# A change to a kernel

A Trainium2 kernel in raw Bass. Each change is traced through the code before it is run; then its result is given, and at the end why.

## The inputs

From the reference program:

~~~python
D_MODEL = 1024
BATCH = 1
SEQ = 2048
DEPTH = 2
N_A_LAYERS = DEPTH // 2
N_B_LAYERS = DEPTH - N_A_LAYERS
A_HEADS = 8
A_DK = 128
A_DV = 128
A_QK = A_HEADS * A_DK
A_V = A_HEADS * A_DV
A_CONV = 4
A_CONV_CH = 2 * A_QK + A_V
A_CHUNK = 64
A_IN = 2 * A_QK + 2 * A_V + 2 * A_HEADS
B_HEADS = 16
B_DH = 64
B_W = B_HEADS * B_DH
B_BLOCK = 128
B_IN = 2 * B_W
KV_IN = 2 * B_W + B_HEADS
NORM_EPS = 1e-6
kernel_name = "yoco_gdn_fox_sandwich_adaln"
_drawn_inputs = setup_inputs
def setup_inputs(seed: int = 0) -> dict:
    key = jax.random.key(seed)
    ks = iter(jax.random.split(key, 40))
    D = D_MODEL
    na, nb = N_A_LAYERS, N_B_LAYERS
    def nrm(shape, scale):
        return scale * jax.random.normal(next(ks), shape, jnp.float32)
    x = nrm((BATCH, SEQ, D), 1.0)
    c = nrm((BATCH, D), 1.0)
    a_mod_w = nrm((na, D, 3 * D), 0.5 * D ** -0.5)
    a_mod_b = nrm((na, 3 * D), 0.02)
    a_pre_g = 1.0 + nrm((na, D), 0.05)
    a_post_g = 1.0 + nrm((na, D), 0.05)
    a_w_in = nrm((na, D, A_IN), D ** -0.5)
    a_conv_w = nrm((na, A_CONV, A_CONV_CH), A_CONV ** -0.5)
    a_a_log = jnp.log(jax.random.uniform(next(ks), (na, A_HEADS), jnp.float32, 1.0, 16.0))
    dt = jnp.exp(jax.random.uniform(next(ks), (na, A_HEADS), jnp.float32, math.log(1e-3), math.log(0.1)))
    a_dt_bias = dt + jnp.log(-jnp.expm1(-dt))
    a_o_gain = 1.0 + nrm((na, A_DV), 0.05)
    a_w_out = nrm((na, A_V, D), A_V ** -0.5)
    kv_mod_w = nrm((D, 2 * D), 0.5 * D ** -0.5)
    kv_mod_b = nrm((2 * D,), 0.02)
    kv_norm_g = 1.0 + nrm((D,), 0.05)
    kv_w = jnp.concatenate([nrm((D, 2 * B_W), D ** -0.5), nrm((D, B_HEADS), 0.1 * D ** -0.5)], axis=1)
    kv_b_f = jax.random.uniform(next(ks), (B_HEADS,), jnp.float32, 1.0, 6.0)
    b_mod_w = nrm((nb, D, 3 * D), 0.5 * D ** -0.5)
    b_mod_b = nrm((nb, 3 * D), 0.02)
    b_pre_g = 1.0 + nrm((nb, D), 0.05)
    b_post_g = 1.0 + nrm((nb, D), 0.05)
    b_w_in = nrm((nb, D, B_IN), D ** -0.5)
    b_w_out = nrm((nb, B_W, D), B_W ** -0.5)
    return {"x": x, "c": c,
            "a_mod_w": a_mod_w, "a_mod_b": a_mod_b, "a_pre_g": a_pre_g, "a_post_g": a_post_g,
            "a_w_in": a_w_in, "a_conv_w": a_conv_w, "a_a_log": a_a_log, "a_dt_bias": a_dt_bias,
            "a_o_gain": a_o_gain, "a_w_out": a_w_out,
            "kv_mod_w": kv_mod_w, "kv_mod_b": kv_mod_b, "kv_norm_g": kv_norm_g, "kv_w": kv_w,
            "kv_b_f": kv_b_f,
            "b_mod_w": b_mod_w, "b_mod_b": b_mod_b, "b_pre_g": b_pre_g, "b_post_g": b_post_g,
            "b_w_in": b_w_in, "b_w_out": b_w_out}
def setup_inputs(seed=0):
    import zlib
    import numpy as np
    out = dict(_drawn_inputs(seed))
    spreads = {}
    factors = {'a_post_g': 3.306,
     'a_o_gain': 3.317,
     'kv_mod_b': 3.79,
     'kv_norm_g': 4.288,
     'b_mod_b': 2.873,
     'b_pre_g': 3.5,
     'b_post_g': 3.694}
    for name, (base, spread) in spreads.items():
        noise = np.random.default_rng([zlib.crc32(name.encode()), seed]).standard_normal(out[name].shape)
        drawn = base * np.exp(spread * noise) if base else spread * noise
        out[name] = __import__('jax').numpy.asarray(drawn.astype(out[name].dtype))
    for name, factor in factors.items():
        out[name] = (out[name] * factor).astype(out[name].dtype)
    return out
~~~

## The kernel

This version passes the check below. Parts that the changes do not touch are left out, as marked.

~~~python
import itertools
from collections import namedtuple
import math
from contextlib import ExitStack
import concourse.bass as bass
from concourse import mybir
F32 = mybir.dt.float32
F32R = mybir.dt.float32r
BF16 = mybir.dt.bfloat16
U8 = mybir.dt.uint8
ALU = mybir.AluOpType
ACT = mybir.ActivationFunctionType
AX = mybir.AxisListType
P = 128
D = 1024
KC = D // P
SEQ = 2048
BLK = 512
NB = SEQ // BLK
NT = SEQ // P
AH = 8
# ... lines 22 to 39 left out
    def sem(self, name):
        self.sems.append(self.nc.alloc_semaphore(f"{self.name}_{name}"))
        return self.sems[-1]
# ... lines 43 to 52 left out
        self.eng, self.sem, self.base, self.n = eng, sem, 0, 0
# ... lines 54 to 58 left out
    def wait(self):
        self.eng.wait_ge(self.sem, self.base + self.n)
# ... lines 61 to 69 left out
        ins = nc.tensor.matmul(out, w_low[:, k], h_high[:, k], start=False, stop=k == KC - 1)
    return ins
class Mark:
    def __init__(self, st, name, per=1):
        self.sem, self.per = st.sem(name), per
    def done(self, ins):
        return ins.then_inc(self.sem, 1)
    def wait(self, eng, rnd, part=0):
        if rnd >= 0:
            eng.wait_ge(self.sem, rnd * self.per + part + 1)
HG = AH // 2
NC = SEQ // P
SB = 32
# ... lines 83 to 92 left out
def deltanet_projection(nc, x, c_cols, mods, s_mod, a_pre_g, a_w_in, a_conv_w, gate_cols, s_qkv, s_z, s_abT, s_G, s_cols, s_qh, s_PT, s_D,
                        s_X, s_B5, s_B6, s_r, following):
    QK, V = 2 * AH, AH
    QW, QS = D // 4, P // 4
    TILES = QK + 2 * V
    FIRST = QK + 2
# ... lines 99 to 102 left out
    def kind(T):
        return "qk" if T < QK else "v" if T < QK + V else "z"
    def step(T, n):
        return (T - FIRST) * NB + n
    with Stage(nc, "pa") as st:
        delta = following(st.beside("dr"))
        with nc.sbuf_tensor("pa_w_mod", [P, KC, 2 * D], F32) as w_mod:
# ... lines 110 to 113 left out
        csil, ss, rstd, hcols = st.sb("csil", [P, KC]), st.sb("ss", [P, NT]), st.sb("rstd", [P, NT]), st.sb("hcols", [P, 3, KC])
# ... lines 115 to 117 left out
        ones, ident = st.sb("ones", [P, P]), st.sb("ident", [P, P])
        eps, lnscale, hcol = st.sb("eps", [P, 1]), st.sb("lnscale", [P, 1]), st.sb("hcol", [P, 3])
        gbuf = [st.sb(f"gb{s}", [P, AH, P]) for s in range(2)]
        PT = st.sb("PT", [P, AH, P])
        Bd, X, prod = st.sb("Bd", [P, SB, SB]), st.sb("X", [P, SB, SB]), st.sb("prod", [P, 15 * 16])
        nn = st.sb("nn", [P, 2, NC, AH])
        qk = sil[:, :].rearrange("p (t j) -> p t j", j=P)
        E, B = (sq[:, k * AH * P:(k + 1) * AH * P].rearrange("p (h j) -> p h j", j=P) for k in range(2))
        wab = prod[:, 0:2 * AH * KC].rearrange("p (k f) -> p k f", k=KC)
        araw, braw, atmp, btmp, G, negg, nbeta, beta = (gbuf[1][:, k] for k in range(8))
        mod_bias, mod_row = (acc[:, k * 2 * QW:(k + 1) * 2 * QW].rearrange("p (j f) -> p j f", f=QW) for k in range(2))
        rows = [acc, sil]
        flat_tile = lambda t: t[:, :, :].rearrange("p a b -> p (a b)")
# ... lines 131 to 137 stand in the diff
        mod_sum, mod_cols = y[:, 0:2], [y[:, :, 2 * j:2 * j + 2] for j in range(2)]
        taps_in, w_first, w_in, ab_in = (st.sem(n) for n in ("taps_in", "w_first", "w_in", "ab_in"))
        consts_set, ident_ok, dve_set, w_split, ab_split = (st.sem(n) for n in ("consts_set", "ident_ok", "dve_set", "w_split", "ab_split"))
        ab_full, ab_free, ab_stored, abT_in = (st.sem(n) for n in ("ab_full", "ab_free", "ab_stored", "abT_in"))
        bank_full, bank_free = Mark(st, "bank_full", NB), Mark(st, "bank_free", NB)
        convolved, silu_done, squared, summed, rooted, scaled = (Mark(st, n) for n in (
            "convolved", "silu_done", "squared", "summed", "rooted", "scaled"))
        stored, late_stored = [st.pool_sem(f"stored{s}") for s in range(2)], st.pool_sem("late_stored")
        dve_step, act_step = st.sem("dve_step"), st.sem("act_step")
        gates_dve, gates_act, turned, nn_ok, g_stored, cols_stored = (st.sem(n) for n in (
            "gates_dve", "gates_act", "turned", "nn_ok", "g_stored", "cols_stored"))
        qk_in, pt_stored, d_stored, m_stored, bd_in, x_stored, solve = (st.sem(n) for n in (
            "qk_in", "pt_stored", "d_stored", "m_stored", "bd_in", "x_stored", "solve"))
        gb_in, qh_stored = ([st.sem(f"{n}{s}") for s in range(2)] for n in ("gb_in", "qh_stored"))
        abs_ok, e_ok, eg_ok, qh_ok = Mark(st, "abs_ok"), Mark(st, "e_ok", 2), Mark(st, "eg_ok", 2), Mark(st, "qh_ok", 2)
        gram_ok, qkg_ok, b_ok, pt_ok, masked = (Mark(st, n, 2) for n in ("gram_ok", "qkg_ok", "b_ok", "pt_ok", "masked"))
        xt_ok, begun_half, begun = Mark(st, "xt_ok"), Mark(st, "begun_half"), Mark(st, "begun")
        c_in, c_ready, gain_in, bias_in, row_ok, turned_cols, cols_ok = (st.sem(n) for n in (
            "c_in", "c_ready", "gain_in", "bias_in", "row_ok", "turned_cols", "cols_ok"))
        x_in = [st.sem(f"x_in{s}") for s in range(len(xs))]
        wm_in = [st.sem(f"wm_in{s}") for s in range(len(W_PIECES) - 1)]
# ... lines 159 to 166 stand in the diff
        first_w, first_b = mods[0][:2]
        later = mods[2:]
        def projected(eng):
            bank_full.wait(eng, TILES - 1, NB - 1)
        def mod_summed_at(T):
            return (T - 3) // 2 if T % 2 and 3 <= T < 3 + 2 * len(later) else None
        def weights(i):
            return a_w_in[:, 2 * i * P:2 * (i + 1) * P].rearrange("(k p) f -> p k f", p=P)
        @block.sync
        def _(sp):
            def load_x(i):
                if i >= len(xs):
                    sp.wait_ge(turned_x, KC * (i // 4 - 1))
                sp.dma_start(xs[i % len(xs)], x[i * P:(i + 1) * P, :]).then_inc(x_in[i % len(xs)], 16)
            def load_mod(m):
                w, b, j = later[m // KC]
                sp.dma_start(mw[m % len(mw)], w[m % KC * P:(m % KC + 1) * P, j * D:(j + 1) * D]).then_inc(mw_in[m % len(mw)], 16)
            def store_mod(p):
                sp.wait_ge(mod_copied, p + 1)
                sp.dma_start(s_mod[0, (p + 2) * D:(p + 3) * D].rearrange("(q f) -> q f", f=QW), mrow[0:P:QS]).then_inc(mod_stored, 16)
            sp.dma_start(csil[:, :], c_cols).then_inc(c_in, 16)
            for i in range(4):
                load_x(i)
            for n in range(2):
                sp.dma_start(mod_bias[0:P:QS, n], first_b[n * D:(n + 1) * D].rearrange("(q f) -> q f", f=QW)).then_inc(bias_in, 16)
            sp.dma_start(hcols[:, 0], a_pre_g).then_inc(gain_in, 16)
            for s, (a, b) in enumerate(itertools.pairwise(W_PIECES)):
                sp.dma_start(w_mod[:, a:b], first_w[a * P:b * P, 0:2 * D].rearrange("(k p) f -> p k f", p=P)).then_inc(wm_in[s], 16)
            sp.dma_start(wab, a_w_in[:, 4 * D:4 * D + 2 * AH].rearrange("(k p) f -> p k f", p=P)).then_inc(ab_in, 16)
            sp.dma_start(wraw[:, :, :], weights(0)).then_inc(w_first, 16)
            for i in range(4, 8):
                load_x(i)
            for i in range(8, NT):
                load_x(i)
            sp.dma_start(taps[:, :, :], a_conv_w).then_inc(taps_in, 16)
            sp.dma_start(hcol[:, 0:2], gate_cols).then_inc(abT_in, 16)
            sp.wait_ge(ab_free, NB)
            sp.dma_start(s_abT, acc[0:2 * AH, :]).then_inc(ab_stored, 16)
            sp.wait_ge(turned_x, NB * KC)
            for m in range(KC * len(later)):
# ... lines 207 to 213 stand in the diff
            for n, t in enumerate((araw, braw)):
                sp.dma_start(t, s_abT[n * AH:(n + 1) * AH].rearrange("h (c j) -> c h j", j=P)).then_inc(abT_in, 16)
            store_mod(len(later) - 1)
            sp.wait_ge(mod_stored, 16 * len(later))
            def load_qk(c):
                if c:
                    qkg_ok.wait(sp, c - 1, 1)
                    qh_ok.wait(sp, c - 1, 1)
                sp.dma_start(qk, s_qkv[c, :, 0:2 * AH]).then_inc(qk_in, 16)
            def load_gb(c):
                if c >= 2:
                    sp.wait_ge(qh_stored[c % 2], 16 * (c // 2))
                sp.dma_start(gbuf[c % 2][:, :, :], s_G[c].unsqueeze(0).to_broadcast([P, AH, P])).then_inc(gb_in[c % 2], 16)
# ... lines 227 to 234 left out
            def load_batch(b):
# ... lines 236 to 238 left out
                sp.dma_start(Bd[:, :, :], s_D[b].rearrange("b c h i j -> (b c h) i j")).then_inc(bd_in, 16)
            def store_batch(b):
                xt_ok.wait(sp, b)
                for blk in range(4):
                    sp.dma_start(s_X[blk, :, 4 * b:4 * b + 4].rearrange("i c h j -> (c h) i j"),
                                 Bd[blk * SB:(blk + 1) * SB]).then_inc(x_stored, 16)
            sp.wait_ge(gates_dve, 7)
            sp.dma_start(s_G.rearrange("c h j -> (c h) j"), G).then_inc(g_stored, 16)
            for s in range(2):
                sp.wait_ge(stored[s], 16 * QK // 2)
# ... lines 249 to 282 left out
            sp.wait_ge(late_stored, 16 * (TILES - QK))
            delta.sync(sp, lambda: store_batch(BATCHES - 1), lambda: sp.wait_ge(x_stored, 64 * BATCHES))
        @block.gpsimd
        def _(pool):
# ... lines 287 to 300 left out
                for q in range(2):
                    pt_ok.wait(pool, c, q)
                    x = PT[:, group(q)]
                    masked.done(g.affine_select(out=x, in_=x, compare_op=ALU.is_ge, fill=0.0, base=0, pattern=[[0, HG], [1, P]],
                                                channel_multiplier=-1))
            def begin_batch(b):
                pool.wait_ge(bd_in, 16 * (b + 1))
                xt_ok.wait(pool, b - 1)
                begun_half.done(g.affine_select(out=X[:, :, :], in_=Bd[:, :, :], compare_op=ALU.is_gt, fill=0.0, base=0,
                                                pattern=[[1, SB], [-1, SB]], channel_multiplier=0))
                begun_half.wait(pool, b)
# ... lines 312 to 328 stand in the diff
                pool.dma_start(s_qkv[:, :, T].rearrange("c p j -> p c j"), chunk_major(rows[T % 2][:, :])).then_inc(stored[T % 2], 16)
            for T in range(QK, TILES + 1):
                for n in range(NB):
                    if n == 0 and T > QK and kind(T - 1) == "z":
                        bank_free.wait(pool, T - 1, NB - 1)
                        pool.dma_start(s_z[:, :, T - 1 - QK - V].rearrange("c p j -> p c j"), chunk_major(ybuf[:, 3:])).then_inc(late_stored, 16)
                    if n == 2 and T > QK and kind(T - 1) == "v":
                        silu_done.wait(pool, T - 1)
                        pool.dma_start(s_qkv[:, :, T - 1].rearrange("c p j -> p c j"), chunk_major(acc[:, :])).then_inc(late_stored, 16)
                    q = step(T, n)
                    if q >= -1 and q % 3 == 2 and (q + 1) // 3 < NC:
# ... lines 340 to 344 left out
                    if (T, n) == (TILES - 1, 2):
# ... lines 346 to 350 left out
                        pool.wait_ge(w_split, TILES)
# ... lines 352 to 355 left out
        def _(pe):
# ... lines 357 to 364 left out
            def turn(m):
# ... lines 366 to 369 left out
                for t in range(4):
                    ins = nc.tensor.transpose(norm[:, m % 4, t * P:(t + 1) * P], xs[(4 * n + t) % len(xs)][:, k * P:(k + 1) * P], ident[:, :])
                ins.then_inc(turned_x, 1)
            def modulation():
                pe.wait_ge(c_ready, 1)
                for k in range(KC):
                    if k in W_PIECES:
                        pe.wait_ge(wm_in[W_PIECES.index(k)], 16)
                    for j in range(2):
                        for at in range(4):
                            ins = nc.tensor.matmul(mod_sum[at * QS:at * QS + 1, j, 0:QW], csil[:, k:k + 1],
                                                   w_mod[:, k, j * D + at * QW:j * D + (at + 1) * QW], start=k == 0, stop=k == KC - 1)
                ins.then_inc(summed_mod, 1)
                pe.wait_ge(row_ok, 4)
                for j in range(2):
                    for k in range(KC):
                        at = k // 2 * QS
# ... lines 387 to 420 left out
                        for m in range((n + 1) * KC, (n + 1) * KC + 4):
                            turn(m)
                    ins = pass_of(n, 0, k)
                bank_full.done(ins)
                if n + 1 < NB:
                    for m in range((n + 1) * KC + 4, (n + 2) * KC):
                        turn(m)
            for T in range(TILES):
                if T:
                    pe.wait_ge(w_split, T + 1)
                for n in range(NB):
# ... lines 432 to 442 stand in the diff
                        squared.wait(pe, T - 1)
                        for m in range(NB):
                            ins = nc.tensor.matmul(norm[m * QS:(m + 1) * QS, 2], ones[:, 0:QS], sq[:, m * BLK:(m + 1) * BLK],
                                                   start=True, stop=True)
                        summed.done(ins)
                    if n == NB - 1 and mod_summed_at(T) is not None:
                        pe.wait_ge(mod_copied, mod_summed_at(T) + 1)
                    if T == QK + 1 and n == 0:
                        pe.wait_ge(gates_dve, 13)
                        rooted.wait(pe, QK - 1)
                        for m, x in enumerate((negg, nbeta, beta, nbeg, ekg, egl)):
                            ins = nc.tensor.transpose(norm[:, m // 4, (m % 4) * P:(m % 4 + 1) * P], x, ident[:, :])
# ... lines 455 to 463 left out
            bank_free.wait(pe, TILES - 1, NB - 1)
            delta.tensor(pe)
        @block.vector
        def _(dve):
            v = nc.vector
            steps = Steps(dve, dve_step)
            v.memset(ones[:, :], 1.0).then_inc(consts_set, 1)
# ... lines 471 to 481 left out
            def split_next(T):
                if T + 2 < TILES:
                    dve.wait_ge(w_in, 16 * ((T + 2) // 2))
                    split(T % 2, wraw[:, :, (T % 2) * P:(T % 2 + 1) * P], w_split)
            def convolve(T):
                to = rows[T % 2] if T < QK else acc
                if T >= QK:
                    silu_done.wait(dve, T - 1)
                if 2 <= T <= QK:
# ... lines 491 to 494 left out
                if T > QK:
                    dve.wait_ge(late_stored, 16 * (T - QK))
                for j in range(4):
                    x, w = ybuf[:, j:j + SEQ], taps[:, T, j:j + 1]
                    if j == 0:
                        steps.did(v.tensor_scalar(to[:, :], x, w, None, ALU.mult))
                        continue
                    steps.wait()
                    ins = v.scalar_tensor_tensor(to[:, :], x, w, to[:, :], ALU.mult, ALU.add)
                    steps.did(ins) if j < 3 else convolved.done(ins)
            def scale(T):
                dve.wait_ge(r_in, 16 * (T + 1))
                scaled.done(v.tensor_tensor(rows[T % 2][:, :], rows[T % 2][:, :], sq[:, :], ALU.mult))
            def later_mod(T):
# ... lines 509 to 520 stand in the diff
                gates.did(v.tensor_scalar(araw, araw, hcol[:, 1:2], None, ALU.add))
                gates.wait()
                gates.did(v.scalar_tensor_tensor(atmp, araw, -1.0, araw, ALU.mult, ALU.max))
                gates.did(v.scalar_tensor_tensor(btmp, braw, -1.0, braw, ALU.mult, ALU.max))
            def gates_second():
                dve.wait_ge(gates_act, 5)
                gates.did(v.scalar_tensor_tensor(atmp, araw, 0.0, atmp, ALU.max, ALU.add))
                gates.wait()
                gates.did(v.tensor_scalar(atmp, atmp, hcol[:, 2:3], -1.0, ALU.mult, ALU.mult))
                gates.wait()
                gates.did(v.scalar_tensor_tensor(btmp, braw, 0.0, btmp, ALU.min, ALU.subtract))
                gates.did(v.tensor_tensor_scan(G, ones[:, :], atmp, 0.0, ALU.mult, ALU.add))
                gates.wait()
                last = G[:, P - 1:P]
                gates.did(v.tensor_scalar(negg, G, -1.0, None, ALU.mult))
# ... lines 536 to 546 stand in the diff
            def decayed(c):
                if c:
                    dve.wait_ge(d_stored, 64 * c)
                    dve.wait_ge(m_stored, 48 * c)
                for g in range(2):
                    gram_ok.wait(dve, c, g)
                    e_ok.wait(dve, c, g)
                    for hd in heads(g):
                        ins = v.scalar_tensor_tensor(B[:, hd], at_head(psG, g, hd), nn[:, 1, c, hd:hd + 1], E[:, hd], ALU.mult, ALU.mult)
                    b_ok.done(ins)
                if c:
# ... lines 558 to 564 left out
            def eliminate(m):
# ... lines 566 to 569 left out
                solved.did(v.tensor_tensor(t, Bd[:, m + 1:SB, m:m + 1].to_broadcast([P, n, m]),
                                           X[:, m:m + 1, 0:m].to_broadcast([P, n, m]), ALU.mult))
                solved.wait()
                solved.did(v.tensor_tensor(X[:, m + 1:SB, 0:m], X[:, m + 1:SB, 0:m], t, ALU.add))
            def solve_part(b, part):
# ... lines 575 to 579 left out
                if part == len(cuts) - 2:
                    solved.wait()
                    xt_ok.done(v.tensor_copy(Bd[:, :, :], X[:, :, :].rearrange("p i j -> p j i")))
# ... lines 583 to 585 left out
            def scale_x(n):
                dve.wait_ge(rooted_x, n + 1)
                for i in range(4 * n, 4 * (n + 1)):
                    v.tensor_scalar(xs[i % len(xs)], xs[i % len(xs)], rstd[:, i:i + 1], None, ALU.mult).then_inc(scaled_x, 1)
            def mod_columns():
                dve.wait_ge(summed_mod, 1)
                dve.wait_ge(bias_in, 32)
                for at in range(0, P, QS):
                    v.tensor_tensor(mod_row[at:at + 1], mod_sum[at:at + 1, :, 0:QW], mod_bias[at:at + 1], ALU.add).then_inc(row_ok, 1)
# ... lines 595 to 599 left out
                v.scalar_tensor_tensor(scale, mod_cols[1], 1.0, gain, ALU.add, ALU.mult).then_inc(cols_ok, 1)
# ... lines 601 to 608 left out
            scale_x(0)
            mod_columns()
            make(0)
            dve.wait_ge(w_first, 16)
            split(0, wraw[:, :, 0:P], w_split)
            for n in range(1, NB):
                scale_x(n)
                make(n)
            dve.wait_ge(ab_full, NB)
            split(1, wraw[:, :, P:2 * P], w_split)
            for T in range(TILES + 1):
# ... lines 620 to 637 stand in the diff
                        decayed(q // 3)
                    if (T, n) == (TILES - 2, 2):
                        dve.wait_ge(d_stored, 64 * NC)
                        dve.wait_ge(m_stored, 48 * NC)
                        delta.vector_first(dve)
                    for at, b in SOLVE_AT.items():
                        if at <= q < at + (4 if b < BATCHES - 1 else 3):
                            solve_part(b, q - at)
                    if (T, n) == (TILES - 2, 2):
                        delta.vector_second(dve)
            projected(dve)
            delta.vector(dve, solve_rest)
        @block.scalar
        def _(act):
            a = nc.scalar
            steps = Steps(act, act_step)
            gates = Steps(act, gates_act)
            def gates_first():
                act.wait_ge(abT_in, 48)
                gates.did(a.activation(hcol[:, 2:3], hcol[:, 0:1], ACT.Exp))
# ... lines 658 to 665 stand in the diff
                    gates.did(a.activation(x, x, ACT.Exp))
            def decays(c):
                s = c % 2
                act.wait_ge(gb_in[s], 16 * (c // 2 + 1))
                if c == 0:
                    act.wait_ge(nn_ok, 1)
                    for t in range(2):
                        act.wait_ge(stored[t], 16 * QK // 2)
                pt_ok.wait(act, c - 1, 1)
                for hd in range(AH):
                    ins = a.activation(E[:, hd], gbuf[s][:, hd], ACT.Abs, bias=nn[:, 0, c, hd:hd + 1])
# ... lines 677 to 682 left out
            def square_x(i):
                act.wait_ge(x_in[i % len(xs)], 16 * (i // len(xs) + 1))
                if i:
                    act.wait_ge(squared_x, i)
                a.activation(junk, xs[i % len(xs)], ACT.Square, accum_out=ss[:, i:i + 1]).then_inc(squared_x, 1)
            def root_x(n):
                at = slice(4 * n, 4 * (n + 1))
                act.wait_ge(squared_x, 4 * (n + 1))
                a.activation(ss[:, at], ss[:, at], ACT.Ln, bias=eps[:, :], scale=1.0 / D).then_inc(logged_x, 1)
                act.wait_ge(logged_x, n + 1)
                a.activation(rstd[:, at], ss[:, at], ACT.Exp, scale=-0.5).then_inc(rooted_x, 1)
            def modulate(n):
                for m in range(n * KC, (n + 1) * KC):
# ... lines 696 to 699 left out
                    a.activation(hs[m % 4], norm[:, m % 4], ACT.Identity, scale=hcols[:, 1, k:k + 1], bias=hcols[:, 2, k:k + 1])\
# ... lines 701 to 709 left out
            a.activation(csil[:, :], csil[:, :], ACT.Silu).then_inc(c_ready, 1)
# ... lines 711 to 715 left out
            act.wait_ge(cols_ok, 2)
            for n in range(NB):
                modulate(n)
                keep_ab(n)
            for T in range(TILES):
                for n in range(NB):
                    bank_full.wait(act, T, n)
                    if n == 0:
                        if kind(T) != "z" or T == QK + V:
                            convolved.wait(act, T - 1)
# ... lines 726 to 738 stand in the diff
                        summed.wait(act, T - 1)
                        steps.did(a.activation(sq[:, 0:BLK], norm[:, 2], ACT.Ln, bias=eps[:, :]))
                        steps.wait()
                        rooted.done(a.activation(sq[:, 0:BLK], sq[:, 0:BLK], ACT.Exp, scale=-0.5))
                        rooted.wait(act, T - 1)
                        act.dma_start(s_r, sq[0:P:QS, 0:BLK]).then_inc(r_stored, 16)
# ... lines 745 to 750 stand in the diff
                        row = rows[T % 2][:, :]
                        silu_done.done(a.activation(row, row, ACT.Silu))
                        silu_done.wait(act, T)
                        scaled.wait(act, T - 1)
# ... lines 755 to 762 stand in the diff
    def __init__(self, nc, ctx, name, s_uT, w_out):
        self.w = ctx.enter_context(nc.sbuf_tensor(f"{name}_wraw", [P, KC, D], F32))
        self.u = ctx.enter_context(nc.sbuf_tensor(f"{name}_u", [P, 2, KC, P], F32))
        self.w_in = [nc.alloc_semaphore(f"{name}_w_in{k}") for k in range(KC)]
        self.u_in = [nc.alloc_semaphore(f"{name}_u_first{s}") for s in range(2)]
        self.s_uT, self.w_out = s_uT, w_out
    def load_weights(self, sp, k):
        sp.dma_start(self.w[:, k], self.w_out[k * P:(k + 1) * P, :]).then_inc(self.w_in[k], 16)
    def load_activations(self, sp, s):
        sp.dma_start(self.u[:, s], self.s_uT.rearrange("(k p) t -> p k t", p=P)[:, :, s * P:(s + 1) * P]).then_inc(self.u_in[s], 16)
Delta = namedtuple("Delta", "sync_first sync_second sync gpsimd_first gpsimd tensor_first tensor vector_first vector_second vector scalar fetched")
def delta_rule(nc, st, s_qkv, s_z, s_cols, s_qh, s_PT, s_X, s_B5, s_B6, o_gain, s_uT, w_out):
    C = P
    with st.ctx:
# ... lines 777 to 788 left out
        ident, ones = st.sb("ident", [P, P]), st.sb("ones", [P, P])
# ... lines 790 to 883 left out
        def spread(to, of, mask, n):
            return nc.gpsimd.tensor_tensor(to.rearrange("p q (b j) -> p q b j", b=n), of.unsqueeze(2).to_broadcast([P, of.shape[1], n, P // n]),
                                           mask.unsqueeze(1).to_broadcast([P, of.shape[1], n, P // n]), ALU.mult)
# ... lines 887 to 990 left out
        def norms(pe, c, f):
            for g in range(2):
                sq_ok.wait(pe, c, g)
                if g and f is not None:
                    l6_out.wait(pe, f)
                norm_ok.done(mm(psF[:, g], ones[:, :], flat(sq, g), start=True, stop=True))
# ... lines 997 to 1002 left out
        def tensor(pe):
            pe.wait_ge(dve_set, 4)
            for c in range(NC):
                f = c + 1 if c + 1 < NC else None
                state_products(pe, c)
                if f is not None:
                    first_merge(pe, f, c)
                solve(pe, c)
                if f is not None:
                    second_merge(pe, f, c)
                state_and_out(pe, c)
                if f is not None:
# ... lines 1015 to 1021 left out
        def vector_first(dve):
            v = nc.vector
            v.memset(ones[:, :], 1.0)
# ... lines 1025 to 1036 left out
        def vector(dve, beside):
# ... lines 1038 to 1040 left out
            def residual(c, g):
# ... lines 1042 to 1044 left out
                for h in heads(g):
                    ins = stt(R[:, h], at_head(psA, g, h), cols[:, NBEG, c, h:h + 1], bv[c % 2][:, h], ALU.mult, ALU.add)
# ... lines 1047 to 1067 left out
            def update(c, g):
                st_ok.wait(dve, c, g)
                for h in heads(g):
                    ins = stt(S[:, h], S[:, h], cols[:, EGL, c, h:h + 1], at_head(psA, g, h), ALU.mult, ALU.add)
# ... lines 1072 to 1104 left out
            for c in range(NC):
# ... lines 1106 to 1113 left out
                if f is not None:
# ... lines 1115 to 1117 left out
                if f is not None:
# ... lines 1119 to 1124 left out
        def scalar(act):
# ... lines 1126 to 1170 left out
            for c in range(NC):
                f = c + 1 if c + 1 < NC else None
                if f is not None:
# ... lines 1174 to 1176 left out
                if f is not None:
# ... lines 1178 to 1181 left out
                if f is not None:
# ... lines 1183 to 1186 left out
def projections_and_attention(nc, s_xnT, s_mod, kv_gain, kv_w, kv_b_f, b_gain, b_w, s_K, s_V, s_F, s_Q, s_ZT, s_u2T,
# ... lines 1188 to 1191 left out
    SHIFT_KV, SCALE_KV, SHIFT_B, SCALE_B = 3 * D, 4 * D, 5 * D, 6 * D
# ... lines 1193 to 1231 left out
    with Stage(nc, "at") as st:
        with nc.sbuf_tensor("at_front", [P, 2, KC, BLK], F32), nc.sbuf_tensor("at_late", [P, 8, D], F32) as late:
            pass
        with nc.sbuf_tensor("at_w1_raw", [P, KC, D], F32) as w1_raw, nc.sbuf_tensor("at_u1_raw", [P, 2, KC, P], F32) as u1_raw, \
                nc.sbuf_tensor("at_post1", [P, D], F32) as post1:
# ... lines 1237 to 1241 left out
        with nc.sbuf_tensor("at_probs", [P, 2, 2, 2, BLK], F32) as probs, nc.sbuf_tensor("at_plain", [P, KC, BLK], F32) as plain:
# ... lines 1243 to 1252 left out
        ident, ident_b, ones = st.sb("ident", [P, P]), st.sb("ident_b", [P, P], BF16), st.sb("ones", [P, P])
# ... lines 1254 to 1258 left out
        gate1, ss1 = st.sb("gate1", [P, D]), st.sb("ss1", [P, 4, 1])
# ... lines 1260 to 1263 left out
        V = [x[:, 0:SEQ].rearrange("p (k d) -> p k d", d=P) for x in spare]
# ... lines 1265 to 1273 left out
        xt, xo, rows, junk = late[:, 0:2], late[:, 2:4], late[:, 4:6], late[:, 6]
# ... lines 1275 to 1327 left out
        def weights(g):
            kind, j = GROUPS[g]
            w = kv_w if kind in "kv" else b_w
            at = (0 if kind in "kq" else D) + j * BLK
# ... lines 1332 to 1355 left out
        def _(pool):
# ... lines 1357 to 1359 left out
            pool.dma_start(wg[:, :, :], kv_w[:, 2 * D:2 * D + BH].rearrange("(k p) f -> p k f", p=P)).then_inc(wg_in, 16)
# ... lines 1361 to 1366 left out
            g_.memset(ones[:, :], 1.0).then_inc(bits_set, 1)
# ... lines 1368 to 1388 left out
            def add_up(R):
                u, n = UNIT_OF[R], ADDED[R] - ADDS[R]
                (_, _, off_a), (_, _, off_b) = tiles(R)
                xs, to = probs[:, R % 2, :, 1], sum_g[:, u % 2]
                if R == START[u]:
                    total_ok.wait(pool, u - 2)
                    if off_b:
                        probs_ok.wait(pool, 4 * R + 1)
                        g_summed.done(g_.tensor_copy(to[:, 0:off_b], xs[:, 0, 0:off_b]))
                    probs_ok.wait(pool, 4 * R + 3)
                    g_summed.done(g_.tensor_tensor(to[:, off_b:BLK], xs[:, 0, off_b:BLK], xs[:, 1, off_b:BLK], ALU.add))
                else:
                    for t, off in ((0, off_a), (1, off_b)):
                        probs_ok.wait(pool, 4 * R + 2 * t + 1)
                        g_summed.wait(pool, n + t - 1)
                        g_summed.done(g_.tensor_tensor(to[:, off:BLK], to[:, off:BLK], xs[:, t, off:BLK], ALU.add))
# ... lines 1405 to 1415 left out
        def load_one(sp, p, n):
            for to, of in zip((K1, Q1), sources(p, n)):
                sp.dma_start(to[p % 2][0:DH, :, columns(n)].bitcast(F32), of[1]).then_inc(one_in[p % 2][n], 16)
# ... lines 1419 to 1421 left out
        def load_two(sp, p, n):
            s, at, pair = p % 2, columns(n), slice(p * 2 * P, (p + 1) * 2 * P)
            queries = sources(p, n)[1]
            for to, of in ((K2[s][:, :, at].bitcast(F32), s_K[pair, at].rearrange("(h p) t -> p h t", p=P)),
                           (Q2[s][0:DH, :, at].bitcast(F32), queries[1]), (Q2[s][DH:P, :, at].bitcast(F32), queries[0])):
                sp.dma_start(to, of).then_inc(two_in[s][n], 16)
# ... lines 1428 to 1437 left out
        def load_values(sp, p, n):
            s, at = p % 2, columns(n)
            for to, of in ((V[s][:, n * NQ:(n + 1) * NQ], s_V[at, p * P:(p + 1) * P].rearrange("(k t) d -> t k d", t=P)),
                           (Z[s][:, at], s_ZT[p * P:(p + 1) * P, at])):
                sp.dma_start(to, of).then_inc(values_in[s][n], 16)
        @block.sync
        def _(sp):
            def load_columns(gain, scale_at, shift_at, scale, shift):
                sp.dma_start(cols[:, scale], gain).then_inc(cols_in[scale], 16)
                for to, at in ((acc[:, scale * KC:(scale + 1) * KC], scale_at), (cols[:, shift], shift_at)):
                    sp.dma_start(to, s_mod[0, at:at + D].rearrange("(k p) -> p k", p=P),
# ... lines 1449 to 1497 left out
            sp.dma_start(gate1[:, :], s_mod[:, gate1_at:gate1_at + D].to_broadcast([P, D])).then_inc(rows1_in, 16)
            sp.dma_start(post1[:, :], post1_g.to_broadcast([P, D])).then_inc(rows1_in, 16)
# ... lines 1500 to 1558 left out
            for u, (p, qb) in enumerate(UNITS):
# ... lines 1560 to 1573 left out
                if u == len(UNITS) - 2:
                    logits_ok.wait(sp, 4 * ROUNDS - 1)
                    sp.dma_start(rows[:, 0], s_mod[:, gate_at:gate_at + D].to_broadcast([P, D])).then_inc(rows_in, 16)
                    sp.dma_start(rows[:, 1], post_g.to_broadcast([P, D])).then_inc(rows_in, 16)
# ... lines 1578 to 1592 left out
        def _(pe):
# ... lines 1594 to 1619 left out
            def gate_tile():
# ... lines 1621 to 1623 left out
                for k in range(KC):
                    for h in (h_high, h_low):
                        for n in range(NB):
                            ins = mm(Y[F_BLOCK % NB][n * SB:(n + 1) * SB], wg_scaled[:, k], h[:, PHYS[n], k].bitcast(F32),
                                     start=k == 0 and h is h_high, stop=k == KC - 1 and h is h_low)
                bank_full.done(ins)
            def bias(g):
# ... lines 1631 to 1635 left out
                if GROUPS[g][0] == "v":
                    ins = mm(total, ones[:, :], acc[:, :], start=True, stop=True)
                else:
                    for t in range(TPG):
                        ins = mm(total[:, t:t + 1], acc[:, t * P:(t + 1) * P], ones[:, 0:1], start=True, stop=True)
                bias_ok.done(ins)
            def gate_bias():
                pe.wait_ge(acc_f_step, 2)
                for n in range(NB):
                    ins = mm(total[n * SB:(n + 1) * SB, 8:9], acc_f[:, :], ones[:, 0:1], start=True, stop=True)
# ... lines 1646 to 1698 left out
            def sum_tiles(u, turned):
# ... lines 1700 to 1702 left out
                for h, x in enumerate((sum_v, sum_g)):
                    ins = mm(total[h * DH:(h + 1) * DH], ones[:, 0:DH], x[:, u % 2], start=True, stop=True)
# ... lines 1705 to 1815 left out
        def _(dve):
# ... lines 1817 to 1824 left out
            def make_columns(scale):
                dve.wait_ge(cols_in[scale], 48)
                raw = acc[:, scale * KC:(scale + 1) * KC]
                cols_ok.done(stt(cols[:, scale], raw, 1.0, cols[:, scale], ALU.add, ALU.mult))
# ... lines 1829 to 1834 left out
            def accumulate(g):
# ... lines 1836 to 1840 left out
                for k in range(KC):
                    x, by = wraw[:, k], shift_of(g)[:, k:k + 1]
                    if k:
                        acc_step.wait(dve, g * (KC - 1) + k - 1)
                        ins = stt(acc[:, :], x, by, acc[:, :], ALU.mult, ALU.add)
# ... lines 1846 to 1848 left out
            def gate_weights():
                dve.wait_ge(wg_in, 16)
                dve.wait_ge(masks_set, 1)
                wide = lambda x: x.unsqueeze(2).to_broadcast([P, KC, BH])
# ... lines 1853 to 1856 left out
                v.tensor_reduce(acc_f[:, 0:BH], shifted.rearrange("p k f -> p f k"), AX.X, ALU.add).then_inc(acc_f_step, 1)
# ... lines 1858 to 1860 left out
            def softplus():
# ... lines 1862 to 1866 left out
                gate_dve.done(v.tensor_reduce(sum_f[:, :], fe[:, :], AX.X, ALU.add))
            def cumulate():
                gate_act.wait(dve, 3)
                gate_dve.done(v.tensor_tensor_scan(fx[:, :], ones[:, 0:1].to_broadcast([P, BLK]), fe[:, :], 0.0, ALU.mult, ALU.add))
                gate_dve.wait(dve, 5)
                gate_dve.done(v.tensor_scalar(fx[:, :], fx[:, :], fcol[:, 1:2], None, ALU.add))
# ... lines 1873 to 1876 left out
            def low(x):
# ... lines 1878 to 1881 left out
                dve_freed.done(stt(parts[:, NB + at], Y[b % NB], bcol[:, g % 2, t:t + 1], parts[:, at].bitcast(F32), ALU.add, ALU.subtract))
            def value(x):
# ... lines 1884 to 1888 left out
                dve_freed.done(v.tensor_tensor(parts[:, n].bitcast(F32), Y[b % NB], row[:, :], ALU.add))
# ... lines 1890 to 1915 left out
            def finish1(c):
# ... lines 1917 to 1926 left out
                out1_ok.done(v.tensor_tensor(xo1[:, s], xo1[:, s], xt1[:, s], ALU.add))
# ... lines 1928 to 2001 left out
            def first_two(R):
                u = UNIT_OF[R]
                off = tiles(R)[1][2]
                xs, to = probs[:, R % 2, :, 0], sum_v[:, u % 2]
                total_ok.wait(dve, u - 2)
                if off:
                    probs_ok.wait(dve, 4 * R)
                    v_summed.done(v.tensor_copy(to[:, 0:off], xs[:, 0, 0:off]))
                probs_ok.wait(dve, 4 * R + 2)
                v_summed.done(v.tensor_tensor(to[:, off:BLK], xs[:, 0, off:BLK], xs[:, 1, off:BLK], ALU.add))
            def add_up(R, t):
# ... lines 2013 to 2016 left out
                to = sum_v[:, u % 2, off:BLK]
                v_summed.done(v.tensor_tensor(to, to, probs[:, R % 2, t, 0, off:BLK], ALU.add))
# ... lines 2019 to 2040 left out
            def finish(c):
# ... lines 2042 to 2050 left out
                out_ok.done(v.tensor_tensor(xo[:, s], xo[:, s], xt[:, s], ALU.add))
# ... lines 2052 to 2080 left out
        def _(act):
# ... lines 2082 to 2162 left out
            def root(c):
# ... lines 2164 to 2166 left out
                squared.done(a.activation(junk, y[s], ACT.Square, accum_out=ss[:, s]))
                squared.wait(act, c)
                logged_y.done(a.activation(ss[:, s], ss[:, s], ACT.Ln, bias=eps[:, :], scale=1.0 / D))
# ... lines 2170 to 2174 left out
            def root1(r, of, c):
# ... lines 2176 to 2178 left out
                logged1.done(a.activation(ss1[:, col], ss1[:, col], ACT.Ln, bias=eps[:, :], scale=1.0 / D))
# ... lines 2180 to 2251 left out
def build(nc, a, out):
    dram = lambda name, shape, dt=F32: nc.dram_tensor(name, shape, dt).ap()
    s_mod = dram("s_mod", (1, 8 * D))
    mods = [(w, b, j) for w, b in ((a["a_mod_w"][0], a["a_mod_b"][0]), (a["kv_mod_w"], a["kv_mod_b"]), (a["b_mod_w"][0], a["b_mod_b"][0]))
            for j in range(w.shape[1] // D)]
# ... lines 2257 to 2261 left out
    s_uT = dram("s_uT", (D, SEQ))
# ... lines 2263 to 2265 left out
    s_x1, s_xnT1 = dram("s_x1", (SEQ, D)), dram("s_xnT", (D, SEQ))
    s_K, s_V, s_F = dram("s_K", (BH * P, SEQ)), dram("s_V", (SEQ, D)), dram("s_Fp", (BH, 2, SEQ))
    s_Q, s_ZT, s_u2T = dram("s_Q", (BH * P, SEQ)), dram("s_ZT", (D, SEQ)), dram("s_u2T", (D, SEQ))
    projections_and_attention(nc, s_xnT1, s_mod, a["kv_norm_cols"], a["kv_w"], a["kv_b_f_col"], a["b_pre_cols"], a["b_w_in"][0],
                              s_K, s_V, s_F, s_Q, s_ZT, s_u2T, a["b_w_out"][0], 7 * D, a["b_post_g"], s_x1, out[0],
                              fetched, s_uT, 2 * D, a["a_post_g"], a["x"][0])
def kernel(**inputs):
# ... lines 2273 to 2289 left out
    out = nc.dram_tensor("out_0_dram", (1, SEQ, D), F32, kind="ExternalOutput").ap()
# ... lines 2291 to 2293 left out
~~~

## The check

Each version is built for the chip and then run in the instruction-level simulator with its race detector on. The run must end, and the outputs must be finite and agree with the reference within bounds. A version can fail by a data race, a semaphore race, a deadlock, NaN or inf, wrong values, a read of memory that it has not written, or a refusal by the build. The simulator fills memory that was never written with NaN and refuses most reads of bytes that still belong to an earlier tile.

## Change 1, to the kernel above

~~~diff
--- before.py
+++ after.py
@@ -131,7 +131,8 @@
         xs = [ybuf[:, 3:3 + D], ybuf[:, 3 + D:3 + 2 * D], flat_tile(gbuf[0]), flat_tile(gbuf[1]), flat_tile(PT), flat_tile(X),
               sil[:, 0:D], sil[:, D:2 * D]]
         hs = [sq[:, m * BLK:(m + 1) * BLK] for m in range(4)]
-        junk, mw, macc, mrow = flat_tile(Bd), (xs[2], xs[3], xs[5]), xs[4], flat_tile(Bd)[:, 0:QW]
+        junk, mw, macc = flat_tile(Bd), (xs[2], xs[3], xs[5]), (xs[4], flat_tile(Bd))
+        mrow = nn[:, :, :, :].rearrange("p k c h -> p (k c h)")
         cols, nbeg, ekg, egl = PT[:, 0:4], PT[:, 4], PT[:, 5], PT[:, 6]
         y, norm = st.ps("y", [P, NB, BLK]), st.ps("norm", [P, NB, BLK])
         psG, psQ = norm[:, 0:2], norm[:, 2:4]
@@ -159,8 +160,8 @@
         squared_x, logged_x, rooted_x, scaled_x, turned_x, h_scaled, h_rounded, h_made = (st.sem(n) for n in (
             "squared_x", "logged_x", "rooted_x", "scaled_x", "turned_x", "h_scaled", "h_rounded", "h_made"))
         mw_in = [st.sem(f"mw_in{s}") for s in range(len(mw))]
-        mb_in, mod_step, mod_summed, mod_copied, mod_stored = (st.sem(n) for n in (
-            "mb_in", "mod_step", "mod_summed", "mod_copied", "mod_stored"))
+        mb_in = [st.sem(f"mb_in{s}") for s in range(2)]
+        mod_step, mod_summed, mod_copied, mod_stored = (st.sem(n) for n in ("mod_step", "mod_summed", "mod_copied", "mod_stored"))
         mod_zero, summed_mod = (st.sem(n) for n in ("mod_zero", "summed_mod"))
         r_stored, r_in = (st.sem(n) for n in ("r_stored", "r_in"))
         block = st.block()
@@ -207,7 +208,7 @@
                 if m >= len(mw):
                     sp.wait_ge(mod_step, m - len(mw) + 1)
                 load_mod(m)
-                if m % KC == 1 and m > KC:
+                if m % KC == 4 and m > KC:
                     store_mod(m // KC - 1)
             sp.wait_ge(mod_step, KC * len(later))
             sp.wait_ge(ab_stored, 16)
@@ -312,17 +313,18 @@
                 begun.done(g.affine_select(out=X[:, :, :], in_=X[:, :, :], compare_op=ALU.not_equal, fill=1.0, base=0,
                                            pattern=[[1, SB], [-1, SB]], channel_multiplier=0))
             def begin_mod(piece):
-                if piece == 0:
+                if piece < 2:
                     pool.wait_ge(turned_x, NB * KC)
                 else:
-                    pool.wait_ge(mod_summed, piece)
-                g.memset(macc, 0.0).then_inc(mod_zero, 1)
+                    pool.wait_ge(mod_summed, piece - 1)
+                g.memset(macc[piece % 2], 0.0).then_inc(mod_zero, 1)
                 pool.wait_ge(mod_zero, piece + 1)
                 w, b, j = later[piece]
-                pool.dma_start(macc[0:1], b[j * D:(j + 1) * D].unsqueeze(0)).then_inc(mb_in, 16)
+                pool.dma_start(macc[piece % 2][0:1], b[j * D:(j + 1) * D].unsqueeze(0)).then_inc(mb_in[piece % 2], 16)
+            begin_mod(0)
             for T in range(QK):
-                if T % 2 == 0 and T // 2 < len(later):
-                    begin_mod(T // 2)
+                if T % 2 == 0 and T // 2 + 1 < len(later):
+                    begin_mod(T // 2 + 1)
                 pool.wait_ge(r_stored, 16 * (T + 1))
                 pool.dma_start(sq[:, :], s_r.rearrange("n t -> (n t)").unsqueeze(0).to_broadcast([P, SEQ])).then_inc(r_in, 16)
                 scaled.wait(pool, T)
@@ -432,11 +434,11 @@
                     if T:
                         bank_free.wait(pe, T - 1, n)
                         bank_full.done(passes(n, T % 2))
-                    if n == 1 and mod_summed_at(T) is not None:
+                    if n == 0 and mod_summed_at(T) is not None:
                         pe.wait_ge(mod_step, KC * (mod_summed_at(T) + 1))
                         rooted.wait(pe, T - 2)
                         for m in range(NB):
-                            ins = nc.tensor.matmul(norm[m * QS:(m + 1) * QS, 0, 0:QW], ones[:, 0:QS], macc[:, m * QW:(m + 1) * QW],
+                            ins = nc.tensor.matmul(norm[m * QS:(m + 1) * QS, 0, 0:QW], ones[:, 0:QS], macc[mod_summed_at(T) % 2][:, m * QW:(m + 1) * QW],
                                                    start=True, stop=True)
                         ins.then_inc(mod_summed, 1)
                     if n == NB - 2 and 1 <= T <= QK:
@@ -509,12 +511,13 @@
                 if T == 0:
                     dve.wait_ge(c_ready, 1)
                 if T % 2 == 0:
-                    dve.wait_ge(mb_in, 16 * (T // 2 + 1))
+                    dve.wait_ge(mb_in[T // 2 % 2], 16 * (T // 4 + 1))
                 for m in range(T * KC // 2, (T + 1) * KC // 2):
                     dve.wait_ge(mw_in[m % len(mw)], 16 * (m // len(mw) + 1))
                     if m:
                         dve.wait_ge(mod_step, m)
-                    v.scalar_tensor_tensor(macc, mw[m % len(mw)], csil[:, m % KC:m % KC + 1], macc, ALU.mult, ALU.add).then_inc(mod_step, 1)
+                    to = macc[T // 2 % 2]
+                    v.scalar_tensor_tensor(to, mw[m % len(mw)], csil[:, m % KC:m % KC + 1], to, ALU.mult, ALU.add).then_inc(mod_step, 1)
             gates = Steps(dve, gates_dve)
             def gates_first():
                 dve.wait_ge(abT_in, 48)
@@ -536,11 +539,13 @@
                 gates.did(v.tensor_tensor(nbeg, btmp, G, ALU.add))
                 gates.did(v.tensor_scalar(ekg, G, last, -1.0, ALU.subtract, ALU.mult))
                 gates.did(v.tensor_copy(egl, last.to_broadcast([P, P])))
+            def gates_last():
                 dve.wait_ge(gates_act, 9)
                 gates.did(v.tensor_scalar(nbeta, beta, -1.0, None, ALU.mult))
                 gates.did(v.tensor_scalar(nbeg, nbeg, -1.0, None, ALU.mult))
             def keep_columns():
                 dve.wait_ge(turned, 1)
+                dve.wait_ge(mod_stored, 16 * len(later))
                 v.tensor_copy(nn[:, :, :, :].rearrange("p k c h -> p (k c h)"), norm[:, 0, 0:2 * P]).then_inc(nn_ok, 1)
                 v.tensor_copy(cols[:, 0:2].rearrange("p k c -> p (k c)"), norm[:, 0, 2 * P:4 * P]).then_inc(nn_ok, 1)
                 v.tensor_copy(cols[:, 2:4].rearrange("p k c -> p (k c)"), norm[:, 1, 0:2 * P]).then_inc(nn_ok, 1)
@@ -620,18 +625,21 @@
                 for n in range(NB):
                     q = step(T, n)
                     if n == NB - 1 and T < TILES:
+                        if T == QK - 2:
+                            gates_first()
                         bank_full.wait(dve, T, n)
-                        split_next(T)
                         if kind(T) != "z":
                             bank_free.wait(dve, T, n)
                             convolve(T)
                         if 1 <= T <= QK:
                             scale(T - 1)
+                        split_next(T)
                         if T < 2 * len(later):
                             later_mod(T)
                         if T == QK - 2:
-                            gates_first()
                             gates_second()
+                        if T == QK - 1:
+                            gates_last()
                     if T == QK + 1 and n == 1:
                         keep_columns()
                     if q >= 0 and q % 3 == 0 and q // 3 < NC:
@@ -658,8 +666,10 @@
                 act.wait_ge(gates_dve, 3)
                 for x in (atmp, btmp):
                     gates.did(a.activation(x, x, ACT.Exp, scale=-1.0))
-                    gates.wait()
+                gates.wait()
+                for x in (atmp, btmp):
                     gates.did(a.activation(x, x, ACT.Ln, bias=1.0))
+            def gates_second():
                 act.wait_ge(gates_dve, 11)
                 gates.did(a.activation(beta, btmp, ACT.Exp))
                 for x in (nbeg, ekg, egl):
@@ -726,13 +736,13 @@
                         else:
                             act.wait_ge(late_stored, 16 * (T - QK))
                     bank_free.done(a.activation(ybuf[:, 3 + n * BLK:3 + (n + 1) * BLK], y[:, n], ACT.Silu if kind(T) == "z" else ACT.Copy))
-                    if n == 1 and mod_summed_at(T) is not None:
+                    if n == 0 and mod_summed_at(T) is not None:
                         p = mod_summed_at(T)
                         act.wait_ge(mod_summed, p + 1)
                         if p:
                             act.wait_ge(mod_stored, 16 * p)
                         a.activation(mrow, norm[:, 0, 0:QW], ACT.Copy).then_inc(mod_copied, 1)
-                    if n == 0 and T % 2 == 0 and T + 2 < TILES:
+                    if n == NB - 2 and T % 2 == 0 and T + 2 < TILES:
                         act.wait_ge(w_split, T + 2)
                         act.dma_start(wraw[:, :, :], weights(T // 2 + 1)).then_inc(w_in, 16)
                     if n == NB - 2 and 1 <= T <= QK:
@@ -745,6 +755,10 @@
                     q = step(T, n)
                     if q >= -2 and (q + 2) % 3 == 0 and (q + 2) // 3 < NC:
                         decays((q + 2) // 3)
+                if T == QK - 2:
+                    gates_first()
+                if T == QK - 1:
+                    gates_second()
                 if kind(T) != "z":
                     convolved.wait(act, T)
                     if T < QK:
@@ -755,8 +769,6 @@
                         squared.done(a.activation(sq[:, :], row, ACT.Square))
                     else:
                         silu_done.done(a.activation(acc[:, :], acc[:, :], ACT.Silu))
-                if T == QK - 2:
-                    gates_first()
             delta.scalar(act)
     return delta.fetched
 class Fetched:
~~~

### Trace

1. Hunks in order.
- `macc` becomes a pair, `xs[4]` (PT) and Bd. `mrow` moves from Bd to nn.
- `mb_in` becomes two semaphores.
- `store_mod` moves from `m % KC == 1` to `m % KC == 4`.
- `begin_mod` runs one piece ahead and alternates buffers.
- The PE piece sum moves from n=1 to n=0 and reads `macc[p % 2]`.
- `later_mod` selects buffer and semaphore by `T // 2 % 2`.
- `gates_last` is split out; `keep_columns` gains a `mod_stored` wait.
- DVE runs `gates_first` earlier and `split_next` after `scale`.
- ACT groups its Exps and Lns and gains `gates_second`.
- The ACT `mrow` copy moves to n=0, the weight DMA to n=2, and the gates sit before `convolved.wait`.

2. Constants. The mod matrices give 3+2+3 = 8 pieces, so `later` has 6. Piece p is accumulated at DVE T=2p and 2p+1 and summed by PE at T=2p+3. QK=16 and TILES=32.

3. Shapes. nn is 2·16·8 = 256 floats per partition, and QW is 256, so `mrow` fits exactly. Bd is 32·32 = 1024 = D, so `macc[1]` holds a piece. No buffer grows. `mb_in` adds one semaphore; the full total cannot be formed because delta's list is left out.

4. Is Bd still `junk` when `begin_mod(1)` clears it? Pool waits `turned_x` ≥ 32. The transposes follow `scale_x`, which waits `rooted_x`, and the root waits `squared_x`. All sixteen Square writes are therefore finished. PT as `xs[4]` has been transposed by then too.

5. Buffer reuse. `begin_mod(2)` waits `mod_summed` ≥ 1, so piece 0 in `macc[0]` has been read. `begin_mod(5)` waits 4, covering piece 3 in `macc[1]`. The memset completes through `mod_zero` ≥ piece+1 before the bias DMA is issued.

6. `mb_in` values. T=0: slot 0 ≥ 16. T=2: slot 1 ≥ 16. T=4: slot 0 ≥ 32. T=10: slot 1 ≥ 48, its third DMA. The next DMA into a slot follows `mod_summed`, hence the DVE use of the previous one, so no two are in flight on one semaphore. DMA completion needs the full 16 per transfer, as the Trainium skill's DMA page says, and each wait asks for that.

7. Can Pool's look-ahead block itself? `begin_mod(p)` at pool T=2p-2 waits for PE's sum at T=2p-1, n=0. That sum needs `mod_step` ≥ 8(p-1) from DVE T=2p-3, and `rooted` of tile 2p-3 from ACT T=2p-2, n=2. It needs `w_split` ≥ 2p from `split_next(2p-3)`. The only r row Pool holds back is tile 2p-2, which ACT stores at T=2p-1, n=2. The rows for earlier tiles were already served. For p=2: pool T=2, PE T=3, no cycle.

8. Does the moved store stall sync in a cycle? m=12 loads, then `store_mod(0)` waits `mod_copied` ≥ 1 at ACT T=3, n=0. DVE T=2 needs only m=8..11; m=12..15 are needed at T=3, n=3. At m=44, `store_mod(4)` waits for T=11, n=0, while DVE T=10 needs m up to 43. ACT at T=2p+3 waits `mod_stored` ≥ 16p, and sync reaches m=8p+4 after `mod_step` ≥ 8p+2, which DVE T=2p supplies. Stores 0..4 occur in the loop and store 5 after it, six in all.

9. PSUM. PE writes norm bank 0 at n=0, and ACT copies it after `mod_summed`. PE's next norm write, at n=2, is bank 2, a different bank. PE waits `mod_copied` at n=3, so the next bank 0 write at T+2 follows the read. The first bank 0 write at T=3 follows `rooted` of tile 1, which is later in ACT's order than `modulate` and `keep_ab`.

10. `mrow` in nn. ACT rewrites it only after `mod_stored` ≥ 16p. DVE replaces it in `keep_columns` after `mod_stored` ≥ 96, so the last DMA read is closed. `decays(0)` reads nn after `nn_ok`. Sync's first load into Bd also comes after its own `mod_stored` wait, hence after PE read piece 5 at T=13.

11. Gate counts, DVE: `gates_first` 1–3, `gates_second` 4–8 for atmp, atmp, btmp, G, negg, then nbeg, ekg, egl 9–11, and `gates_last` 12–13. ACT: hcol Exp 1, two Exps 2–3, two Lns 4–5, beta and three Exps 6–9. The waits 3, 5, 11, 9, 7 and 13 all match. The single `gates.wait()` before the Lns covers both Exps, because it waits the running count of 3.

12. Gate order. At T=14 DVE runs `gates_first` before any wait on bank 3; it needs `abT_in` 48, which sync supplies after `mod_step` ≥ 48 at T=11. ACT finishes its n loop, so `bank_free(14,3)` is given, then needs `gates_dve` 3. DVE does `convolve(14)`, `scale(13)` and `split_next(14)`, then waits `gates_act` 5, which ACT gives before its `convolved.wait`. At T=15 ACT waits 11, from DVE T=14; DVE then waits 9. PE's wait for 13 is at T=17. No circle.

13. Do the later gates widen a hazard? nbeg, ekg and egl lie in PT, whose last piece is 4, read at PE T=11; DVE's `bank_full(14,3)` wait precedes the write. A load of `gbuf[1]` over beta sits in omitted sync lines. The PE transpose at T=17 already reads negg and beta from there, after count 13.

14. Weights. At even T, ACT at n=2 waits `w_split` ≥ T+2, so both halves of `wraw` are consumed. `split_next(T)` needs 16·(T+2)/2: T=0 wants 16 and T=14 wants 128, and the eighth DMA is issued at T=14, n=2. DVE at n=3 of qk and v tiles already needs ACT's `bank_free(T,3)`. For z tiles DVE at n=3 now needs ACT through n=2. ACT's `decays` by then wait on chunk steps earlier than DVE's n=3, and the same step residues occur in v tiles.

15. `split_next` after `convolve` and `scale`: it still follows `bank_full(T,3)`, so slot T%2 is free. ACT's `w_split` wait at T needs DVE T-1, whose `scale(T-2)` row was stored at ACT T-1, n=2. It closes.

16. Weighing. No step yields a fault. The riskiest new access is the reuse of nn as `mrow`, closed by `dve.wait_ge(mod_stored, 16 * len(later))`. Next is Bd as the second accumulator, closed by `turned_x` and `mod_summed`. The remaining risk is in the omitted sync and chunk lines. The forecast is a pass.

Verdict before the run: it passes the check (chance of passing: 86 in 100).

### Result

The version passed the check. It also gave the right result on a Trainium2 chip.

## Why change 1 passed

A near version failed with a semaphore race:

~~~text
SemaphoreRace: DVE (I-7424) waits for semaphore $243 pa_mb_in >= 16, which can be met by Pool (I-916) (incremented it to 16) and also by Pool (I-920) (incremented it to 32): on hardware the wait may pass after either.
~~~

From that version to this one:

~~~diff
--- before.py
+++ after.py
@@ -161,6 +161,6 @@
             "squared_x", "logged_x", "rooted_x", "scaled_x", "turned_x", "h_scaled", "h_rounded", "h_made"))
         mw_in = [st.sem(f"mw_in{s}") for s in range(len(mw))]
-        mb_in, mod_step, mod_summed, mod_copied, mod_stored = (st.sem(n) for n in (
-            "mb_in", "mod_step", "mod_summed", "mod_copied", "mod_stored"))
+        mb_in = [st.sem(f"mb_in{s}") for s in range(2)]
+        mod_step, mod_summed, mod_copied, mod_stored = (st.sem(n) for n in ("mod_step", "mod_summed", "mod_copied", "mod_stored"))
         mod_zero, summed_mod = (st.sem(n) for n in ("mod_zero", "summed_mod"))
         r_stored, r_in = (st.sem(n) for n in ("r_stored", "r_in"))
@@ -321,5 +321,5 @@
                 pool.wait_ge(mod_zero, piece + 1)
                 w, b, j = later[piece]
-                pool.dma_start(macc[piece % 2][0:1], b[j * D:(j + 1) * D].unsqueeze(0)).then_inc(mb_in, 16)
+                pool.dma_start(macc[piece % 2][0:1], b[j * D:(j + 1) * D].unsqueeze(0)).then_inc(mb_in[piece % 2], 16)
             begin_mod(0)
             for T in range(QK):
@@ -512,5 +512,5 @@
                     dve.wait_ge(c_ready, 1)
                 if T % 2 == 0:
-                    dve.wait_ge(mb_in, 16 * (T // 2 + 1))
+                    dve.wait_ge(mb_in[T // 2 % 2], 16 * (T // 4 + 1))
                 for m in range(T * KC // 2, (T + 1) * KC // 2):
                     dve.wait_ge(mw_in[m % len(mw)], 16 * (m // len(mw) + 1))
~~~

The change issues piece 1's bias load early: `begin_mod(0)` is followed at pool T=0 by `begin_mod(1)`. For `piece < 2` both wait only on `turned_x` and on Pool's own memset through `mod_zero`, so two Pool DMAs can be in flight before DVE has used piece 0. With a single `mb_in`, DVE's first wait, `>= 16`, could be met by either load. The near version's message says this: Pool (I-916) raises the semaphore to 16 and Pool (I-920) to 32.

The DMA skill page gives the chip-side rule. Each of these Pool transfers is counted by 16 separate engine completions, so two in-flight DMAs on one semaphore can fill a count before the first has landed. DVE could then accumulate onto row 0 of `macc[0]` before the bias arrives (not run).

`mb_in[piece % 2]` gives each buffer its own count. Within a slot, load p+2 follows `pool.wait_ge(mod_summed, piece - 1)`. That needs PE's sum of the previous piece there, which needs DVE's steps after its `mb_in` wait. The waits are 16, 32, 48 per slot: T=0, 4, 8 for slot 0 and T=2, 6, 10 for slot 1.

The trace in hindsight. The forecast was right. Step 6 decided it: "no two are in flight on one semaphore", with thresholds that recount correctly, and step 5 supplies the `mod_summed` wait behind it. Step 16 ranked the nn and Bd reuse as riskiest, while the near version broke at `mb_in`, which step 6 had already closed. Step 13 relied on left-out `load_gb` call sites, and step 14's "the same step residues occur in v tiles" was a guess without a worked count. The pass settles those two doubts for the simulator's check, and the correct chip run showed no fault there.

To carry over. When a DMA prefetch is moved a piece ahead, check whether two loads can now be in flight on one semaphore before the consumer's wait; use one semaphore per in-flight slot, and recompute each slot's wait threshold.
